# A change to a kernel

A Trainium2 kernel in Tile. Each change is traced through the code before it is run; then its result is given, and at the end why.

## The inputs

From the reference program:

~~~python
D_MODEL = 2048
BATCH = 1
SEQ = 512
DEPTH = 1
CHUNK = 64
D_MIX = D_MODEL
D_A = D_MIX // 2
D_B = D_MIX - D_A
GROUP_DIM = 64
N_GROUPS_A = D_A // GROUP_DIM
N_GROUPS_B = D_B // GROUP_DIM
CONV_A_WIDTH = 3
CONV_B_WIDTH = 31
D_IN = 3 * D_A + 2 * D_B
D_FF = 4 * D_MODEL
EPS = 1e-6
kernel_name = "hybrid_shortconv_conformer_conv_block"
_drawn_inputs = setup_inputs
def setup_inputs(seed: int = 0) -> dict:
    key = jax.random.key(seed)
    ks = jax.random.split(key, 16)
    f32 = jnp.float32
    def normal(k, shape, scale):
        return jax.random.normal(k, shape, f32) * scale
    def gain(k, n):
        return jnp.ones((DEPTH, n), f32) + normal(k, (DEPTH, n), 0.02)
    return {
        "x": normal(ks[0], (BATCH, SEQ, D_MODEL), 1.0),
        "mix_pre_gain": gain(ks[1], D_MODEL),
        "w_in": normal(ks[2], (DEPTH, D_MODEL, D_IN), D_MODEL ** -0.5),
        "conv_a_w": normal(ks[3], (DEPTH, CONV_A_WIDTH, D_A), CONV_A_WIDTH ** -0.5),
        "conv_b_w": normal(ks[4], (DEPTH, CONV_B_WIDTH, D_B), CONV_B_WIDTH ** -0.5),
        "conv_b_bias": normal(ks[5], (DEPTH, D_B), 0.02),
        "ln_b_gain": gain(ks[6], D_B),
        "ln_b_bias": normal(ks[7], (DEPTH, D_B), 0.02),
        "w_out": normal(ks[8], (DEPTH, D_MIX, D_MODEL), D_MIX ** -0.5),
        "mix_post_gain": gain(ks[9], D_MODEL),
        "mlp_pre_gain": gain(ks[10], D_MODEL),
        "w_up": normal(ks[11], (DEPTH, D_MODEL, D_FF), D_MODEL ** -0.5),
        "w_down": normal(ks[12], (DEPTH, D_FF, D_MODEL), D_FF ** -0.5),
        "mlp_post_gain": gain(ks[13], D_MODEL),
    }
def setup_inputs(seed=0):
    import zlib
    import numpy as np
    out = dict(_drawn_inputs(seed))
    spreads = {}
    factors = {'conv_b_bias': 3.24,
     'ln_b_gain': 5.826,
     'ln_b_bias': 7.285,
     'mix_post_gain': 3.732,
     'mlp_pre_gain': 13.362,
     'mlp_post_gain': 17.156}
    for name, (base, spread) in spreads.items():
        noise = np.random.default_rng([zlib.crc32(name.encode()), seed]).standard_normal(out[name].shape)
        drawn = base * np.exp(spread * noise) if base else spread * noise
        out[name] = __import__('jax').numpy.asarray(drawn.astype(out[name].dtype))
    for name, factor in factors.items():
        out[name] = (out[name] * factor).astype(out[name].dtype)
    return out
~~~

## The kernel

This version passes the check below.

~~~python
from collections import deque
from contextlib import ExitStack
import concourse.bass as bass
import concourse.tile as tile
from concourse import mybir
from concourse._compat import with_exitstack
F32 = mybir.dt.float32
F32R = mybir.dt.float32r
AF = mybir.ActivationFunctionType
ALU = mybir.AluOpType
P = 128
S = 512
TOK = S // 2
D = 2048
DA = 1024
FF = 8192
EPS = 1e-6
KT = D // P
HALF = KT // 2
WCOLS = HALF * P
TAPS_A = 3
TAPS_B = 31
NB = DA // P
N_UP = FF // P
CHUNK = HALF
N_CHUNK = N_UP // CHUNK
START = 4
UP_PLAIN = 8
MT_B, MT_C, MT_V, MT_VAL, MT_GATE = (i * NB for i in range(5))
_PAR = {}
_at = 0
for _name, _n in (
    ("mix_pre_gain", KT),
    ("conv_a_w", TAPS_A * NB),
    ("conv_b_w", TAPS_B * NB),
    ("conv_b_bias", NB),
    ("ln_b_gain", NB),
    ("ln_b_bias", NB),
    ("mix_post_gain", KT),
    ("mlp_pre_gain", KT),
    ("mlp_post_gain", KT),
):
    _PAR[_name] = _at
    _at += _n
N_PAR = _at
@with_exitstack
def encoder_block(ctx: ExitStack, tc: tile.TileContext, x, par, w_in, w_out, w_up, w_down, out):
    nc = tc.nc
    pool = lambda name, bufs, **kw: ctx.enter_context(tc.tile_pool(name=name, bufs=bufs, **kw))
    const = pool("const", 1)
    stats = pool("stats", 2)
    tmp = pool("tmp", 9)
    raws = pool("raws", 6)
    slots = pool("slots", 42)
    psum = pool("psum", 7, space=bass.MemoryType.PSUM)
    psum_stat = pool("psum_stat", 1, space=bass.MemoryType.PSUM)
    dram = pool("dram", 1, space=bass.MemoryType.DRAM)
    ctx.enter_context(tc.manual_schedule())
    serial = iter(range(1 << 20))
    new = lambda p, shape, dt, tag: p.tile(shape, dt, name=f"{tag}_{next(serial)}", tag=tag)
    scratch = lambda cols=S: new(tmp, [P, cols], F32, "tmp")
    slot = lambda shape, dt=F32: new(slots, shape, dt, "slot")
    bank = lambda cols=S: new(psum, [P, cols], F32, "bank")
    par_sb = const.tile([P, N_PAR], F32, name="par_sb")
    nc.scalar.dma_start(par_sb, par)
    col = lambda name, i: par_sb[:, _PAR[name] + i : _PAR[name] + i + 1]
    ones = const.tile([P, P], F32, name="ones")
    nc.gpsimd.memset(ones, 1.0)
    eps = const.tile([P, 1], F32, name="eps")
    nc.gpsimd.memset(eps, EPS)
    def split(value, hi, lo, gain=None):
        if gain is None:
            nc.scalar.activation(hi, value, AF.Copy)
            nc.vector.tensor_tensor(lo, value, hi.bitcast(F32), op=ALU.subtract)
        else:
            nc.scalar.activation(hi, value, AF.Copy, scale=gain)
            nc.vector.scalar_tensor_tensor(
                out=lo, in0=value, scalar=gain, in1=hi.bitcast(F32), op0=ALU.mult, op1=ALU.subtract
            )
    def split_pair(value, gain=None):
        t = slot([P, 2, S], F32R)
        split(value, t[:, 0, :], t[:, 1, :], gain)
        return t
    class Stationary:
        AHEAD = 6
        def __init__(self):
            self.sources, self.raw, self.jobs, self.high, self.parts = [], [], [], [], []
            self.taken = 0
        def source(self, ap):
            self.sources.append(ap)
            return len(self.sources) - 1
        def load(self, upto):
            while len(self.raw) < min(upto, len(self.sources)):
                t = new(raws, [P, WCOLS], F32, "raw")
                nc.sync.dma_start(t, self.sources[len(self.raw)])
                self.raw.append(t)
        def get(self, n):
            self.load(n + 1)
            return self.raw[n]
        def plain(self, ap):
            n = self.source(ap)
            self.jobs.append((lambda: self.get(n), n + 1))
        def strassen(self, l11, l12, l21, l22):
            n11, n21, n22, n12 = (self.source(a) for a in (l11, l21, l22, l12))
            s = {}
            def add(name, a, b, op=ALU.subtract):
                s[name] = slot([P, WCOLS])
                nc.vector.tensor_tensor(s[name], a, b, op=op)
            def p1():
                return self.get(n11)
            def p6():
                add("s1", self.get(n21), self.get(n22), ALU.add)
                add("s2", s["s1"], self.get(n11))
                return s["s2"]
            def p5():
                return s["s1"]
            def p2():
                return self.get(n12)
            def p7():
                add("s3", self.get(n11), self.get(n21))
                return s["s3"]
            def p4():
                add("s4", self.get(n12), s["s2"])
                return self.get(n22)
            def p3():
                return s["s4"]
            first = n11
            self.jobs += [
                (p1, 0), (p6, 0), (p5, 0), (p2, 0), (p7, first + 2), (p4, first + 4), (p3, first + 4)
            ]
        def prepare(self, upto):
            upto = min(upto, len(self.jobs))
            while len(self.parts) < upto:
                while len(self.high) < min(len(self.parts) + 2, len(self.jobs)):
                    value = self.jobs[len(self.high)][0]()
                    hi = slot([P, WCOLS], F32R)
                    nc.scalar.activation(hi, value, AF.Copy)
                    self.high.append((value, hi))
                value, hi = self.high[len(self.parts)]
                lo = slot([P, WCOLS], F32R)
                nc.vector.tensor_tensor(lo, value, hi.bitcast(F32), op=ALU.subtract)
                done = self.jobs[len(self.parts)][1]
                if done:
                    self.load(done + self.AHEAD)
                self.parts.append((hi, lo))
        def take(self, n, ahead):
            first = self.taken
            self.taken += n
            self.prepare(self.taken + ahead)
            got = self.parts[first : first + n]
            self.parts[first : first + n] = [None] * n
            return got
    W = Stationary()
    halves = lambda w: [w[:, h * WCOLS : (h + 1) * WCOLS] for h in range(2)]
    def plain_tiles(w, order, group=0):
        for h in range(2):
            for m in order[:group]:
                W.plain(halves(w[m])[h])
        for m in order[group:]:
            for h in halves(w[m]):
                W.plain(h)
    short = deque((j, m + j) for j in range(NB) for m in (MT_C, MT_V, MT_B))
    in_plan = []
    for j in range(NB):
        in_plan += [("b", j, MT_GATE + j), ("b", j, MT_VAL + j)]
        if j > 0:
            in_plan += [("a", *short.popleft()) for _ in range(2)]
    in_plan += [("a", *s) for s in short]
    plain_tiles(w_in, [m for _, _, m in in_plan], START)
    plain_tiles(w_out, list(range(KT)), START)
    plain_tiles(w_up, list(range(UP_PLAIN)), START)
    for m in range(UP_PLAIN, N_UP, 2):
        W.strassen(*halves(w_up[m]), *halves(w_up[m + 1]))
    for c in range(N_CHUNK - 1):
        for m in range(KT):
            W.plain(w_down[c, m])
    for _ in range(2):
        for m in range(KT):
            W.plain(w_down[N_CHUNK - 1, m])
    def products(ps, blocks, first=True, last=True):
        todo = []
        for (shi, slo), (mhi, mlo) in blocks:
            todo += [(shi, mlo), (slo, mhi)]
        todo += [(shi, mhi) for (shi, _), (mhi, _) in blocks]
        for n, (s, m) in enumerate(todo):
            nc.tensor.matmul(ps, s, m, start=first and n == 0, stop=last and n == len(todo) - 1)
    def block(part, b):
        return tuple(w[:, b * P : (b + 1) * P] for w in part)
    def both(pair, cols=slice(0, S)):
        return pair[:, 0, cols], pair[:, 1, cols]
    def full_tile(parts, moving):
        ps = bank()
        products(ps, [(block(parts[k // HALF], k % HALF), both(moving[k])) for k in range(KT)])
        return ps
    def k_major(n, make_moving):
        pss = [bank() for _ in range(n)]
        for k in range(KT):
            h, b = divmod(k, HALF)
            if b == 0:
                parts = W.take(n, 0)
            mhi, mlo = both(make_moving(k))
            for ps, part in zip(pss, parts):
                hi, lo = block(part, b)
                nc.tensor.matmul(ps, hi, mlo, start=k == 0, stop=False)
                nc.tensor.matmul(ps, lo, mhi, start=False, stop=False)
                nc.tensor.matmul(ps, hi, mhi, start=False, stop=k == KT - 1)
        return pss
    def column_sums(tiles, cols=S):
        ps = new(psum_stat, [P, S], F32, "sums")
        for n, t in enumerate(tiles):
            nc.tensor.matmul(ps[:, :cols], ones, t, start=n == 0, stop=n == len(tiles) - 1)
        return ps[:, :cols]
    def inverse_root(ps, count, cols=S):
        y, v = scratch(cols), scratch(cols)
        nc.scalar.activation(y, ps, AF.Abs_reciprocal_sqrt, scale=1.0 / count, bias=eps)
        nc.vector.tensor_scalar(
            out=v, in0=ps, scalar1=1.0 / count, scalar2=EPS, op0=ALU.mult, op1=ALU.add
        )
        nc.vector.scalar_tensor_tensor(out=v, in0=v, scalar=-0.5, in1=y, op0=ALU.mult, op1=ALU.mult)
        nc.vector.tensor_tensor(v, v, y, op=ALU.mult)
        r = new(stats, [P, cols], F32, "rstd")
        nc.vector.scalar_tensor_tensor(out=r, in0=v, scalar=1.5, in1=y, op0=ALU.add, op1=ALU.mult)
        return r
    class Sum:
        def __init__(self, cols=S):
            self.total, self.cols = None, cols
        def add(self, t):
            if self.total is None:
                self.total = new(stats, [P, self.cols], F32, "sum")
                nc.gpsimd.tensor_copy(self.total, t)
            else:
                nc.gpsimd.tensor_tensor(self.total, self.total, t, op=ALU.add)
        def square(self, t):
            sq = scratch(self.cols)
            nc.scalar.activation(sq, t, AF.Square)
            return sq
        def add_square(self, t):
            self.add(self.square(t))
    background = deque()
    def pump(n):
        done = 0
        while background and done < n:
            alone, f = background[0]
            if alone and done:
                break
            background.popleft()
            f()
            done += 1
            if alone:
                break
    xs = {}
    def load_x(upto):
        for k in range(len(xs), min(upto, KT)):
            xs[k] = scratch()
            nc.sync.dma_start(xs[k], x[:, k * S : (k + 1) * S])
    x_sum = Sum()
    def mixer_input(k):
        load_x(k + 4)
        t = split_pair(xs[k], col("mix_pre_gain", k))
        x_sum.add_square(xs[k])
        u.append(t)
        return t
    load_x(1)
    W.load(2)
    load_x(2)
    u = []
    pss = k_major(START, mixer_input)
    half_par = const.tile([P, (TAPS_B + 2) * NB], F32, name="half_par")
    half = {}
    for name, at, n in (
        ("conv_b_w", 0, TAPS_B * NB), ("ln_b_gain", TAPS_B * NB, NB), ("ln_b_bias", (TAPS_B + 1) * NB, NB)
    ):
        nc.vector.tensor_scalar(
            out=half_par[:, at : at + n], in0=par_sb[:, _PAR[name] : _PAR[name] + n],
            scalar1=0.5, scalar2=None, op0=ALU.mult,
        )
        half[name] = at
    half_col = lambda name, i: half_par[:, half[name] + i : half[name] + i + 1]
    conv_b, conv_sum = [], Sum()
    norm = {}
    def glu(j, ps_gate, ps_val):
        g = slot([P, TAPS_B - 1 + S])
        nc.gpsimd.memset(g[:, : TAPS_B - 1], 0.0)
        t, v = scratch(), scratch()
        nc.vector.tensor_tensor(t, ps_gate, norm["x"], op=ALU.mult)
        nc.scalar.activation(t, t, AF.Tanh, scale=0.5)
        nc.vector.tensor_tensor(v, ps_val, norm["x"], op=ALU.mult)
        nc.vector.scalar_tensor_tensor(
            out=g[:, TAPS_B - 1 :], in0=t, scalar=1.0, in1=v, op0=ALU.add, op1=ALU.mult
        )
        if j % 2 == 0:
            norm["conv"] = slot([P, 2, S])
        acc = norm["conv"][:, j % 2, :]
        conv_b.append(acc)
        def tap(k):
            w = half_col("conv_b_w", k * NB + j)
            if k == 0:
                nc.vector.tensor_scalar(
                    out=acc, in0=g[:, :S], scalar1=w, scalar2=col("conv_b_bias", j),
                    op0=ALU.mult, op1=ALU.add,
                )
            else:
                nc.vector.scalar_tensor_tensor(
                    out=acc, in0=g[:, k : k + S], scalar=w, in1=acc, op0=ALU.mult, op1=ALU.add
                )
        for k in range(TAPS_B):
            background.append((False, lambda k=k: tap(k)))
        background.append((False, lambda: conv_sum.add(acc)))
    mixed = [None] * KT
    def short_conv(j, ps_c, ps_v, ps_b):
        r = norm["x"]
        c, v = scratch(), scratch()
        nc.vector.tensor_tensor(c, ps_c, r, op=ALU.mult)
        nc.vector.tensor_tensor(v, ps_v, r, op=ALU.mult)
        cv = slot([P, TAPS_A - 1 + S])
        nc.gpsimd.memset(cv[:, : TAPS_A - 1], 0.0)
        nc.vector.tensor_tensor(cv[:, TAPS_A - 1 :], c, v, op=ALU.mult)
        t = scratch()
        w = lambda k: col("conv_a_w", k * NB + j)
        nc.vector.tensor_scalar(out=t, in0=cv[:, :S], scalar1=w(0), scalar2=None, op0=ALU.mult)
        for k in range(1, TAPS_A):
            nc.vector.scalar_tensor_tensor(
                out=t, in0=cv[:, k : k + S], scalar=w(k), in1=t, op0=ALU.mult, op1=ALU.add
            )
        b = scratch()
        nc.vector.tensor_tensor(b, ps_b, r, op=ALU.mult)
        nc.vector.tensor_tensor(b, b, t, op=ALU.mult)
        mixed[j] = split_pair(b)
    ln_sum = Sum()
    def ln_mean():
        norm["mean"] = column_sums([conv_sum.total])
    def ln_center(j):
        t = conv_b[j]
        nc.vector.scalar_tensor_tensor(
            out=t, in0=norm["mean"], scalar=-1.0 / DA, in1=t, op0=ALU.mult, op1=ALU.add
        )
        ln_sum.add_square(t)
    def ln_var():
        norm["var"] = column_sums([ln_sum.total])
    def ln_root():
        norm["ln"] = inverse_root(norm["var"], DA)
    def ln_scale(j):
        t = conv_b[j]
        nc.vector.tensor_tensor(t, t, norm["ln"], op=ALU.mult)
        nc.scalar.activation(
            t, t, AF.Identity, scale=half_col("ln_b_gain", j), bias=half_col("ln_b_bias", j)
        )
        th = scratch()
        nc.scalar.activation(th, t, AF.Tanh)
        nc.vector.scalar_tensor_tensor(out=t, in0=th, scalar=1.0, in1=t, op0=ALU.add, op1=ALU.mult)
        mixed[NB + j] = split_pair(t)
    def layer_norm():
        background.append((True, ln_mean))
        for j in range(NB):
            background.append((False, lambda j=j: ln_center(j)))
        background.append((True, ln_var))
        background.append((False, ln_root))
        for j in range(NB):
            background.append((False, lambda j=j: ln_scale(j)))
    def x_norm():
        norm["x"] = inverse_root(column_sums([x_sum.total]), D)
    held = {"a": [], "b": []}
    evacuate = [x_norm] + [
        lambda j=j: glu(j, pss[2 * j], pss[2 * j + 1]) for j in range(START // 2)
    ]
    for n, (kind, j, m) in enumerate(in_plan[START:]):
        parts = W.take(2, 2)
        if n > 0:
            for f in evacuate:
                f()
            evacuate = []
        ps = full_tile(parts, u)
        if n == 0:
            for f in evacuate:
                f()
            evacuate = []
        held[kind].append(ps)
        if len(held[kind]) == (2 if kind == "b" else 3):
            evacuate.append(
                lambda f=glu if kind == "b" else short_conv, j=j, a=held[kind]: f(j, *a)
            )
            held[kind] = []
            if kind == "b" and j == NB - 1:
                evacuate.append(layer_norm)
        pump(9)
    last_short = evacuate
    o, o_sum = [None] * KT, Sum()
    def keep_output(m, ps):
        if m % 2 == 0:
            norm["o"] = slot([P, 2, S])
        o[m] = norm["o"][:, m % 2, :]
        nc.scalar.activation(o[m], ps, AF.Copy)
        sq = o_sum.square(ps)
        if m < KT - 1:
            o_sum.add(sq)
        return sq
    def mixed_input(k):
        if k == 0:
            for f in last_short:
                f()
        while mixed[k] is None:
            pump(1)
        if k < NB:
            pump(3)
        return mixed[k]
    pss = k_major(START, mixed_input)
    evacuate = [lambda m=m, ps=ps: keep_output(m, ps) for m, ps in enumerate(pss)]
    for m in range(START, KT):
        parts = W.take(2, 2)
        for f in evacuate:
            f()
        ps = full_tile(parts, mixed)
        evacuate = [lambda m=m, ps=ps: keep_output(m, ps)]
    last_sq = evacuate[0]()
    xr = []
    for k in range(0, KT, 2):
        t = slot([P, 2, S])
        nc.sync.dma_start(t, x[:, k * S : (k + 2) * S].rearrange("p (a b) -> p a b", a=2))
        xr.append(t)
    rstd_o = inverse_root(column_sums([o_sum.total, last_sq]), D)
    h_dram = dram.tile([P, KT * S], F32, name="h_dram")
    h_sum = Sum()
    lower, upper = slice(0, TOK), slice(TOK, S)
    mlp_in = []
    def mlp_input(k):
        h, t = xr[k // 2][:, k % 2, :], o[k]
        nc.vector.tensor_tensor(t, t, rstd_o, op=ALU.mult)
        nc.vector.scalar_tensor_tensor(
            out=h, in0=t, scalar=col("mix_post_gain", k), in1=h, op0=ALU.mult, op1=ALU.add
        )
        nc.scalar.activation(o[k], h, AF.Copy, scale=col("mlp_pre_gain", k))
        mlp_in.append(split_pair(o[k]))
        nc.scalar.dma_start(h_dram[:, k * S : (k + 1) * S], h)
        h_sum.add_square(h)
        return mlp_in[k]
    z_dram = dram.tile([P, N_UP * S], F32, name="z_dram")
    def relu_squared(m, value, out):
        nc.scalar.activation(out, value, AF.Relu)
        nc.scalar.activation(out, out, AF.Square)
        nc.scalar.dma_start(z_dram[:, m * S : (m + 1) * S], out)
    def h_norm():
        r = inverse_root(column_sums([h_sum.total]), D)
        nc.vector.tensor_tensor(r, r, r, op=ALU.mult)
        norm["h squared"] = r
    add = lambda out, a, b, op=ALU.add: nc.vector.tensor_tensor(out, a, b, op=op)
    t12, t3, t4 = [], [], []
    def right_sums(i):
        even, odd = o[2 * i], o[2 * i + 1]
        if i % 2 == 0:
            t3.append(slot([P, 4, TOK], F32R))
        if i % 4 == 0:
            t4.append(slot([P, 4, TOK]))
        s12, s3 = scratch(), scratch(TOK)
        add(s12[:, lower], even[:, upper], even[:, lower], ALU.subtract)
        add(s12[:, upper], odd[:, upper], s12[:, lower], ALU.subtract)
        add(s3, odd[:, upper], even[:, upper], ALU.subtract)
        add(t4[i // 4][:, i % 4, :], s12[:, upper], odd[:, lower], ALU.subtract)
        t12.append(split_pair(s12))
        split(s3, t3[i // 2][:, i % 2 * 2, :], t3[i // 2][:, i % 2 * 2 + 1, :])
    def last_right_sum(i):
        split(t4[i // 4][:, i % 4, :], *both(mlp_in[2 * i], upper))
    right_factor = {
        "r11": lambda i: both(mlp_in[2 * i], lower),
        "r21": lambda i: both(mlp_in[2 * i + 1], lower),
        "r22": lambda i: both(mlp_in[2 * i + 1], upper),
        "t1": lambda i: both(t12[i], lower),
        "t2": lambda i: both(t12[i], upper),
        "t3": lambda i: (t3[i // 2][:, i % 2 * 2, :], t3[i // 2][:, i % 2 * 2 + 1, :]),
        "t4": lambda i: both(mlp_in[2 * i], upper),
    }
    pending = deque()
    def run_pending():
        while pending:
            pending.popleft()()
    pss = k_major(START, mlp_input)
    late = [h_norm] + [lambda m=m, ps=ps: relu_squared(m, ps, scratch()) for m, ps in enumerate(pss)]
    for m in range(START, UP_PLAIN):
        parts = W.take(2, 2)
        run_pending()
        ps = full_tile(parts, mlp_in)
        pending.extend(late)
        late = []
        pending.append(lambda m=m, ps=ps: relu_squared(m, ps, scratch()))
        n = HALF // (UP_PLAIN - START)
        for i in range((m - START) * n, (m - START + 1) * n):
            right_sums(i)
    late_sums = deque(range(HALF))
    def product(name):
        (part,) = W.take(1, 3)
        run_pending()
        for _ in range(2):
            if late_sums:
                last_right_sum(late_sums.popleft())
        ps = bank(TOK)
        products(ps, [(block(part, i), right_factor[name](i)) for i in range(HALF)])
        return ps
    def evacuate(f, *args):
        pending.append(lambda: f(*args))
    for m in range(UP_PLAIN, N_UP, 2):
        c1, c2 = scratch(), scratch()
        p1, u = scratch(TOK), scratch(TOK)
        evacuate(nc.scalar.activation, p1, product("r11"), AF.Copy)
        evacuate(add, u, p1, product("t2"))
        p5 = product("t1")
        evacuate(add, c1[:, upper], u, p5)
        evacuate(add, c1[:, lower], p1, product("r21"))
        evacuate(add, u, u, product("t3"))
        evacuate(add, c2[:, upper], u, p5)
        evacuate(add, c2[:, lower], u, product("t4"), ALU.subtract)
        evacuate(relu_squared, m + 1, c2, c2)
        evacuate(add, c1[:, upper], c1[:, upper], product("r22"))
        evacuate(relu_squared, m, c1, c1)
    acc = []
    z, z_raw = {}, {}
    def load_z(k):
        z_raw[k] = scratch()
        nc.sync.dma_start(z_raw[k], z_dram[:, k * S : (k + 1) * S])
    def scale_z(k):
        add(z_raw[k], z_raw[k], norm["h squared"], ALU.mult)
    def split_z(k):
        z[k] = split_pair(z_raw.pop(k))
    def accumulate(c, m, ps, cols):
        if c == 0:
            if m % 2 == 0:
                norm["acc"] = slot([P, 2, S])
            acc.append(norm["acc"][:, m % 2, :])
            nc.scalar.activation(acc[m], ps, AF.Copy)
        else:
            add(acc[m][:, cols], acc[m][:, cols], ps)
    def down_tile(c, m, cols=slice(0, S)):
        (part,) = W.take(1, 3)
        run_pending()
        ps = bank(cols.stop - cols.start)
        products(ps, [(block(part, i), both(z[c * CHUNK + i], cols)) for i in range(CHUNK)])
        pending.append(lambda: accumulate(c, m, ps, cols))
    for k in range(2):
        load_z(k)
    for k in range(CHUNK):
        if k + 2 < CHUNK:
            load_z(k + 2)
        scale_z(k)
        split_z(k)
    for c in range(N_CHUNK - 1):
        for m in range(KT):
            down_tile(c, m)
            k = (c + 1) * CHUNK + m // 2
            if m % 2 == 0:
                load_z(k)
                if m > 0:
                    split_z(k - 1)
            else:
                scale_z(k)
        split_z((c + 2) * CHUNK - 1)
    h_back = {}
    def finish(cols, z_sum, last_sq):
        r = inverse_root(column_sums([z_sum.total, last_sq], TOK), D, TOK)
        for m in range(KT):
            def one(m=m):
                t, h = acc[m][:, cols], h_back[m]
                add(t, t, r, ALU.mult)
                nc.vector.scalar_tensor_tensor(
                    out=h[:, cols], in0=t, scalar=col("mlp_post_gain", m), in1=h[:, cols],
                    op0=ALU.mult, op1=ALU.add,
                )
                nc.sync.dma_start(out[:, m * S + cols.start : m * S + cols.stop], h[:, cols])
            yield one
    todo = deque()
    for n, cols in enumerate((lower, upper)):
        z_sum = Sum(TOK)
        for m in range(KT):
            down_tile(N_CHUNK - 1, m, cols)
            if n == 0:
                if m % 2 == 0:
                    pair = slot([P, 2, S])
                    nc.sync.dma_start(
                        pair, h_dram[:, m * S : (m + 2) * S].rearrange("p (a b) -> p a b", a=2)
                    )
                h_back[m] = pair[:, m % 2, :]
            if m < KT - 1:
                pending.append(lambda m=m, s=z_sum, cols=cols: s.add_square(acc[m][:, cols]))
            if todo and m > 0:
                pending.append(todo.popleft())
        run_pending()
        sq = z_sum.square(acc[KT - 1][:, cols])
        steps = finish(cols, z_sum, sq)
        todo.extend(steps)
        if n == 1:
            while todo:
                todo.popleft()()
def _blocks(w, k_order):
    k, m = w.shape
    w = w.reshape(k // P, P, m // P, P)[k_order]
    return w.transpose(2, 1, 0, 3).reshape(m // P, P, len(k_order) * P)
def _channels(v):
    return v.reshape(-1, P).T
def kernel(**inputs):
    import numpy as np
    import concourse.bacc as bacc
    from concourse.bass_utils import run_bass_kernel_spmd
    a = {k: np.asarray(v) for k, v in inputs.items()}
    natural = list(range(KT))
    even_odd = natural[0::2] + natural[1::2]
    w_up, w_down = a["w_up"][0], a["w_down"][0]
    arrays = {
        "x_in": a["x"][0].T.reshape(KT, P, S).transpose(1, 0, 2).reshape(P, KT * S),
        "par_in": np.concatenate([_channels(a[name][0]) for name in _PAR], axis=1),
        "w_in_in": _blocks(a["w_in"][0], natural),
        "w_out_in": _blocks(a["w_out"][0], natural),
        "w_up_in": np.concatenate(
            [
                _blocks(w_up[:, : UP_PLAIN * P], natural),
                _blocks(w_up[:, UP_PLAIN * P :], even_odd),
            ]
        ),
        "w_down_in": np.stack(
            [
                _blocks(w_down, list(range(c * CHUNK, (c + 1) * CHUNK)))
                for c in range(N_CHUNK)
            ]
        ),
    }
    arrays = {k: np.ascontiguousarray(v) for k, v in arrays.items()}
    nc = bacc.Bacc("TRN2", target_bir_lowering=False, num_devices=1, dynamic_dma_scratch_size=1024)
    args = [nc.dram_tensor(k, v.shape, F32, kind="ExternalInput").ap() for k, v in arrays.items()]
    args.append(nc.dram_tensor("h_out", (P, KT * S), F32, kind="ExternalOutput").ap())
    with tile.TileContext(nc) as tc:
        encoder_block(tc, *args)
    r = run_bass_kernel_spmd(nc, [arrays], core_ids=[0])
    got = r.results[0]["h_out"]
    return got.reshape(P, KT, S).transpose(2, 1, 0).reshape(1, S, D)
~~~

## The check

Each version is built for the chip and then run in the instruction-level simulator with its race detector on. The run must end, and the outputs must be finite and agree with the reference within bounds. A version can fail by a data race, a semaphore race, a deadlock, NaN or inf, wrong values, a read of memory that it has not written, or a refusal by the build. The simulator fills memory that was never written with NaN and refuses most reads of bytes that still belong to an earlier tile. Tile gives a tile its slot at its first write; tiles of one tag take their slots in the order in which the code first writes them, while other ready work may be reordered; a deadlock over slots is found when the kernel is built.

## Change 1, to the kernel above

~~~diff
--- before.py
+++ after.py
@@ -62,7 +62,7 @@
     slot = lambda shape, dt=F32: new(slots, shape, dt, "slot")
     bank = lambda cols=S: new(psum, [P, cols], F32, "bank")
     par_sb = const.tile([P, N_PAR], F32, name="par_sb")
-    nc.scalar.dma_start(par_sb, par)
+    nc.scalar.dma_start(par_sb[:, :KT], par[:, :KT])
     col = lambda name, i: par_sb[:, _PAR[name] + i : _PAR[name] + i + 1]
     ones = const.tile([P, P], F32, name="ones")
     nc.gpsimd.memset(ones, 1.0)
@@ -82,8 +82,8 @@
         split(value, t[:, 0, :], t[:, 1, :], gain)
         return t
     class Stationary:
-        AHEAD = 6
         def __init__(self):
+            self.ahead = 1
             self.sources, self.raw, self.jobs, self.high, self.parts = [], [], [], [], []
             self.taken = 0
         def source(self, ap):
@@ -97,6 +97,22 @@
         def get(self, n):
             self.load(n + 1)
             return self.raw[n]
+        def pieces(self, count):
+            assert not self.raw and not self.parts
+            for n in range(count):
+                self.raw.append(new(raws, [P, WCOLS], F32, "raw"))
+                self.high.append(None)
+                self.parts.append((slot([P, WCOLS], F32R), slot([P, WCOLS], F32R)))
+            raw, parts = list(self.raw), list(self.parts)
+            def load(i):
+                c = slice(i * 2 * P, (i + 1) * 2 * P)
+                for n in range(count):
+                    nc.sync.dma_start(raw[n][:, c], self.sources[n][:, c])
+            def cut(i):
+                c = slice(i * 2 * P, (i + 1) * 2 * P)
+                for n in range(count):
+                    split(raw[n][:, c], *(t[:, c] for t in parts[n]))
+            return load, cut
         def plain(self, ap):
             n = self.source(ap)
             self.jobs.append((lambda: self.get(n), n + 1))
@@ -141,7 +157,7 @@
                 nc.vector.tensor_tensor(lo, value, hi.bitcast(F32), op=ALU.subtract)
                 done = self.jobs[len(self.parts)][1]
                 if done:
-                    self.load(done + self.AHEAD)
+                    self.load(done + self.ahead)
                 self.parts.append((hi, lo))
         def take(self, n, ahead):
             first = self.taken
@@ -159,13 +175,8 @@
         for m in order[group:]:
             for h in halves(w[m]):
                 W.plain(h)
-    short = deque((j, m + j) for j in range(NB) for m in (MT_C, MT_V, MT_B))
-    in_plan = []
-    for j in range(NB):
-        in_plan += [("b", j, MT_GATE + j), ("b", j, MT_VAL + j)]
-        if j > 0:
-            in_plan += [("a", *short.popleft()) for _ in range(2)]
-    in_plan += [("a", *s) for s in short]
+    in_plan = [("b", j, m + j) for j in range(NB) for m in (MT_GATE, MT_VAL)]
+    in_plan += [("a", j, m + j) for j in range(NB) for m in (MT_C, MT_V, MT_B)]
     plain_tiles(w_in, [m for _, _, m in in_plan], START)
     plain_tiles(w_out, list(range(KT)), START)
     plain_tiles(w_up, list(range(UP_PLAIN)), START)
@@ -198,6 +209,8 @@
             h, b = divmod(k, HALF)
             if b == 0:
                 parts = W.take(n, 0)
+            if HALF // 2 <= b and b - HALF // 2 < n:
+                W.prepare(W.taken + b - HALF // 2 + 1)
             mhi, mlo = both(make_moving(k))
             for ps, part in zip(pss, parts):
                 hi, lo = block(part, b)
@@ -236,35 +249,47 @@
             return sq
         def add_square(self, t):
             self.add(self.square(t))
-    background = deque()
+    chains = [deque() for _ in range(3)]
+    norm_steps = deque()
     def pump(n):
-        done = 0
-        while background and done < n:
-            alone, f = background[0]
-            if alone and done:
-                break
-            background.popleft()
-            f()
-            done += 1
-            if alone:
-                break
+        while n > 0:
+            ready = [c for c in chains if c]
+            for c in ready:
+                c.popleft()()
+            n -= len(ready)
+            if not any(chains[:2]) and norm_steps and not norm_steps[0][0]:
+                norm_steps.popleft()[1]()
+                n -= 3
+            elif not ready:
+                return
+    def pump_sums():
+        if not any(chains[:2]) and norm_steps and norm_steps[0][0]:
+            norm_steps.popleft()[1]()
     xs = {}
     def load_x(upto):
         for k in range(len(xs), min(upto, KT)):
             xs[k] = scratch()
             nc.sync.dma_start(xs[k], x[:, k * S : (k + 1) * S])
     x_sum = Sum()
+    load_pieces, cut_pieces = W.pieces(START)
     def mixer_input(k):
-        load_x(k + 4)
+        if k % 2 == 0 and k < HALF:
+            cut_pieces(k // 2)
+        load_x(k + 6)
         t = split_pair(xs[k], col("mix_pre_gain", k))
         x_sum.add_square(xs[k])
         u.append(t)
         return t
-    load_x(1)
-    W.load(2)
-    load_x(2)
+    for i in range(HALF // 2):
+        load_x(min(2 * i + 1, 5))
+        load_pieces(i)
+        load_x(min(2 * i + 2, 5))
+    nc.scalar.dma_start(par_sb[:, KT:], par[:, KT:])
+    W.load(START + 2)
     u = []
     pss = k_major(START, mixer_input)
+    W.ahead = 6
+    x_sums = column_sums([x_sum.total])
     half_par = const.tile([P, (TAPS_B + 2) * NB], F32, name="half_par")
     half = {}
     for name, at, n in (
@@ -303,29 +328,32 @@
                 nc.vector.scalar_tensor_tensor(
                     out=acc, in0=g[:, k : k + S], scalar=w, in1=acc, op0=ALU.mult, op1=ALU.add
                 )
-        for k in range(TAPS_B):
-            background.append((False, lambda k=k: tap(k)))
-        background.append((False, lambda: conv_sum.add(acc)))
+        chains[j % 2].extend((lambda k=k: tap(k)) for k in range(TAPS_B))
+        chains[j % 2].append(lambda: conv_sum.add(acc))
     mixed = [None] * KT
     def short_conv(j, ps_c, ps_v, ps_b):
         r = norm["x"]
-        c, v = scratch(), scratch()
-        nc.vector.tensor_tensor(c, ps_c, r, op=ALU.mult)
-        nc.vector.tensor_tensor(v, ps_v, r, op=ALU.mult)
+        c, v, b, t = (scratch() for _ in range(4))
         cv = slot([P, TAPS_A - 1 + S])
         nc.gpsimd.memset(cv[:, : TAPS_A - 1], 0.0)
-        nc.vector.tensor_tensor(cv[:, TAPS_A - 1 :], c, v, op=ALU.mult)
-        t = scratch()
-        w = lambda k: col("conv_a_w", k * NB + j)
-        nc.vector.tensor_scalar(out=t, in0=cv[:, :S], scalar1=w(0), scalar2=None, op0=ALU.mult)
-        for k in range(1, TAPS_A):
-            nc.vector.scalar_tensor_tensor(
-                out=t, in0=cv[:, k : k + S], scalar=w(k), in1=t, op0=ALU.mult, op1=ALU.add
-            )
-        b = scratch()
-        nc.vector.tensor_tensor(b, ps_b, r, op=ALU.mult)
-        nc.vector.tensor_tensor(b, b, t, op=ALU.mult)
-        mixed[j] = split_pair(b)
+        for to, ps in ((c, ps_c), (v, ps_v), (b, ps_b)):
+            nc.vector.tensor_tensor(to, ps, r, op=ALU.mult)
+        def tap(k):
+            w = col("conv_a_w", k * NB + j)
+            if k == 0:
+                nc.vector.tensor_scalar(
+                    out=t, in0=cv[:, :S], scalar1=w, scalar2=None, op0=ALU.mult
+                )
+            else:
+                nc.vector.scalar_tensor_tensor(
+                    out=t, in0=cv[:, k : k + S], scalar=w, in1=t, op0=ALU.mult, op1=ALU.add
+                )
+        def finish():
+            mixed[j] = split_pair(b)
+        chains[2].append(lambda: nc.vector.tensor_tensor(cv[:, TAPS_A - 1 :], c, v, op=ALU.mult))
+        chains[2].extend((lambda k=k: tap(k)) for k in range(TAPS_A))
+        chains[2].append(lambda: nc.vector.tensor_tensor(b, b, t, op=ALU.mult))
+        chains[2].append(finish)
     ln_sum = Sum()
     def ln_mean():
         norm["mean"] = column_sums([conv_sum.total])
@@ -350,30 +378,24 @@
         nc.vector.scalar_tensor_tensor(out=t, in0=th, scalar=1.0, in1=t, op0=ALU.add, op1=ALU.mult)
         mixed[NB + j] = split_pair(t)
     def layer_norm():
-        background.append((True, ln_mean))
-        for j in range(NB):
-            background.append((False, lambda j=j: ln_center(j)))
-        background.append((True, ln_var))
-        background.append((False, ln_root))
-        for j in range(NB):
-            background.append((False, lambda j=j: ln_scale(j)))
+        norm_steps.append((True, ln_mean))
+        norm_steps.extend((False, lambda j=j: ln_center(j)) for j in range(NB))
+        norm_steps.append((True, ln_var))
+        norm_steps.append((False, ln_root))
+        norm_steps.extend((False, lambda j=j: ln_scale(j)) for j in range(NB))
     def x_norm():
-        norm["x"] = inverse_root(column_sums([x_sum.total]), D)
+        norm["x"] = inverse_root(x_sums, D)
     held = {"a": [], "b": []}
     evacuate = [x_norm] + [
         lambda j=j: glu(j, pss[2 * j], pss[2 * j + 1]) for j in range(START // 2)
     ]
-    for n, (kind, j, m) in enumerate(in_plan[START:]):
+    for kind, j, m in in_plan[START:]:
         parts = W.take(2, 2)
-        if n > 0:
-            for f in evacuate:
-                f()
-            evacuate = []
+        for f in evacuate:
+            f()
+        evacuate = []
+        pump_sums()
         ps = full_tile(parts, u)
-        if n == 0:
-            for f in evacuate:
-                f()
-            evacuate = []
         held[kind].append(ps)
         if len(held[kind]) == (2 if kind == "b" else 3):
             evacuate.append(
@@ -382,7 +404,7 @@
             held[kind] = []
             if kind == "b" and j == NB - 1:
                 evacuate.append(layer_norm)
-        pump(9)
+        pump(10)
     last_short = evacuate
     o, o_sum = [None] * KT, Sum()
     def keep_output(m, ps):
@@ -400,8 +422,6 @@
                 f()
         while mixed[k] is None:
             pump(1)
-        if k < NB:
-            pump(3)
         return mixed[k]
     pss = k_major(START, mixed_input)
     evacuate = [lambda m=m, ps=ps: keep_output(m, ps) for m, ps in enumerate(pss)]
~~~

### Trace

1. Hunks in order.
 - `par_sb` is loaded in two DMAs, columns `:KT` first and `KT:` later.
 - `AHEAD` becomes `self.ahead`, 1 and then 6. This touches tag "raw", 6 buffers.
 - `pieces` fills raws 0..3 and eight "slot" tiles in 256-column pieces.
 - `in_plan` puts all 16 "b" entries first, then 24 "a" entries.
 - `k_major` calls `W.prepare` early when b is 4..7.
 - `background` becomes three `chains` plus `norm_steps`, with `pump` and `pump_sums`.
 - x is loaded up to k+6, tag "tmp", 9 buffers.
 - `x_sums` is formed right after the first `k_major`, tag "sums", 1 bank.
 - `short_conv` is deferred through `chains[2]`.
 - The evacuation at n == 0 now precedes the matmuls; `pump(9)` becomes `pump(10)`; `pump(3)` in `mixed_input` goes.

2. par_sb. `mix_pre_gain` is at offset 0 with KT = 16 columns, and it is the only parameter read inside the first `k_major`. `half_par`, `conv_a_w` and `conv_b_bias` are read after `nc.scalar.dma_start(par_sb[:, KT:], par[:, KT:])` in the code, and Tile tracks that write. Every column has a writer.

3. Pieces, contents. Sources 0..3 are half 0 of the four START tiles, because `plain_tiles` emits `order[:group]` per half. `parts[0:4]` therefore match `take(4, 0)`. `cut_pieces(k // 2)` runs at k = 0, 2, 4, 6 and covers blocks 2i and 2i+1. It is called by `make_moving(k)`, ahead of the matmuls of that k. Block 7 is written at k = 6. `high` receives four `None`, so jobs 4 onward line up. The operands are SBUF F32 and F32R, as `split` already used.

4. Do the raws cycle? Raws 0..3 stay needed until cut 3 at k = 6, and `W.load(6)` takes the last two buffers.
 - k = 4: `prepare(5)` makes hi of 4 and 5 and lo of 4, then `load(5+1)` adds nothing.
 - k = 5: `prepare(6)` makes hi of 6, so raw 6 takes raw 4's buffer, whose last read (lo 4) is earlier. `load(7)` adds nothing.
 - k = 6: raw 7 takes raw 5's buffer, read last at k = 5. `load(8)` adds nothing, and then cut 3 frees 0..3.
 - k = 7: raw 8 has room.
 Each wait points to an earlier instruction. With `ahead` 6, part p loads up to raw p+6 while p+1..p+6 are held, which is six.

5. tmp with x. At k, xs[k]..xs[k+5] are held, six, plus squares. Would a strict ring of nine block? sq[k] would then want xs[k+1]'s place. Slots come from a free pool, though: `u` holds 16 "slot" tiles while many short-lived ones turn over in the same tag, which a ring could not serve. Six plus a square fits nine.

6. x_sums. The one "sums" bank is read by `x_norm` in iteration 0. The next user is `ln_mean`, much later. `x_sum.total` has all 16 squares by then. In iteration 0 the four `pss` banks are read before the fifth bank is written, and the peak stays within 7.

7. Does `norm_steps` get stuck? `pump` never runs a step marked True, and `mixed_input` calls only `pump`, so an unfinished `ln_mean` or `ln_var` would spin the build. Counting:
 - Iteration 0 adds 32 steps to each of chains 0 and 1. glu 2..7 arrive at iterations 2, 4, ..., 12. Five rounds per iteration leave 128 − 65 = 63 in each after iteration 12, and 53 after 14; neither ran empty before.
 - short_conv 0..6 arrive at 15, 18, ..., 33 with 6 steps each. Three iterations give 4 + 4 + 5 = 13 rounds, so 40, 27, 14, 1 remain after 17, 20, 23, 26.
 - Iteration 27 empties all three; `pump` meets the True head and returns once nothing is ready.
 - Iteration 28: `pump_sums` runs `ln_mean`, then four centers. Iteration 29: four more. Iteration 30: `ln_var`, root, scales 0 and 1. Iteration 31: scales 2..4. Iteration 32: scales 5..7.
 All finish before the 36 iterations end. `short_conv(7)` is called at k == 0, and its six steps are run by `pump(1)` at k = 7.

8. Values of the deferred steps. `tap` defaults bind k, while `acc`, `g`, `c`, `v`, `b`, `t` and `cv` belong to one call. Each chain is FIFO, so tap 0 writes before tap 1 reads. `conv_sum` has eight adds before `ln_mean`, since both chains are empty. `ln_sum` has eight before `ln_var`. The "sums" bank of the mean is last read by center 7, ahead of `ln_var`.

9. "slot" count, limit 42. Steady W use is 4 parts plus one hi, 9.
 - k = 7: W 17 + u 8 = 25. k = 15: 17 + 16 = 33.
 - Iteration 12: u 16 + W 9 + conv pairs 4 + g tiles at most 6 = 35.
 - Iteration 30: 16 + 9 + mixed 7 + conv 4 + cv 1 = 37. Iteration 32, scale 7: 16 + 9 + 14 + 1 = 40. Iteration 33: 16 + 9 + 14 + cv 1 = 40, then mixed[6] brings 15 with cv released.
 - Output projection: W 17 + mixed 16 = 33.

10. The MLP `k_major` is the tightest, since early `prepare` adds eight there. o has 8 pairs and xr 8 pairs, released pair by pair.
 - k = 7: W 17 + mlp_in 8 + xr 5 + o 8 = 38.
 - k = 12: 11 + 13 + 2 + 8 = 34. k = 14: 15 + 15 + 1 + 8 = 39.
 - k = 15: 17 + 16 + 1 + 8 = 42.
 Is anything else alive in the tag? `mixed` ended with the last output tile, `t12`, `t3` and `t4` start later, and the jobs up to this part's hi are plain, so no Strassen sums exist. Exactly 42 are held; the last allocation reuses a slot whose readers all lie earlier, xr pair 6 included. The next `take(2, 2)` finds its 4 parts ready.

11. Other tags. tmp at iteration 30: c, v, b, t, the root's y and v, and th, seven at most. "rstd" holds norm x and ln, two; rstd_o comes after both. "sum" holds at most two. At the end of `in_plan`, three banks plus four for the output `k_major` make seven, and the three are read at k == 0 before its first matmul. Tile sizes are unchanged, so SBUF space is too.

12. Engines. The moved operations keep engine and memory; GpSimd touches only SBUF. The Trainium skill's PSUM page bars GpSimd from PSUM, and `conv_sum.add` and `ln_sum` read SBUF tiles.

13. Weighing. No fault was found. The riskiest new access is the write of `mlp_in[15]` with 42 slots held, closed by `xr` pair 6 having been read last at k = 13. Next are raws 6 and 7, closed by lo 4 and lo 5. The forecast is that the version passes, with the remaining doubt in the exact-fit slot count.

Verdict before the run: it passes the check (chance of passing: 87 in 100).

### Result

The version passed the check.

## Why change 1 passed

A near version deadlocked:

~~~text
DeadlockException: Deadlock detected!
Tile raw_40_238 (needed by I-239, InstDMACopy from kernel.py::95) is waiting for a slot of tag 'raw' of pool 'raws' (bufs=6); all of that tag's slots are held by raw_0_86, raw_18_127, raw_39_236, raw_3_89, raw_6_92, raw_9_95.
If the tiles on a line above must be live at the same time, raise bufs= for their tag or give some of them another tag.
  line 645, in kernel: with tile.TileContext(nc) as tc:
~~~

From that version to this one:

~~~diff
--- before.py
+++ after.py
@@ -83,6 +83,6 @@
         return t
     class Stationary:
-        AHEAD = 6
         def __init__(self):
+            self.ahead = 1
             self.sources, self.raw, self.jobs, self.high, self.parts = [], [], [], [], []
             self.taken = 0
@@ -158,5 +158,5 @@
                 done = self.jobs[len(self.parts)][1]
                 if done:
-                    self.load(done + self.AHEAD)
+                    self.load(done + self.ahead)
                 self.parts.append((hi, lo))
         def take(self, n, ahead):
@@ -289,4 +289,5 @@
     u = []
     pss = k_major(START, mixer_input)
+    W.ahead = 6
     x_sums = column_sums([x_sum.total])
     half_par = const.tile([P, (TAPS_B + 2) * NB], F32, name="half_par")
~~~

The tightest place is the "raw" tag in the first `k_major`. `pieces` fills four of its six buffers, and they are read until `cut_pieces(3)` at k = 6. `W.load(START + 2)` fills the other two with sources 4 and 5. The new early `W.prepare` starts at k = 4.

With `self.ahead = 1`, k = 4 calls `load(5 + 1)`, which adds nothing. Raw 6 is requested at k = 5, after the low part of 4 was emitted. Raw 7 is requested at k = 6, after the low part of 5. Each takes a buffer whose last reader stands earlier. `W.ahead = 6` comes only after this `k_major`.

The near version calls `load(5 + 6)` at k = 4. Counting the serial numbers, `raw_0`, `raw_3`, `raw_6` and `raw_9` are the pieces, `raw_18` is source 5 and `raw_39` is source 6, in source 4's buffer. `raw_40`, source 7, finds all six held. Source 5's low part is emitted at k = 5, source 6's later still, and the last cut comes at k = 6, all after the request.

The rule comes from the message and the task's text: a tile needs a free slot of its tag at its first write, and the build finds the cycle.

On a chip. No chip run of this version is shown, and a pass in the simulator leaves that open.

The trace in hindsight. The forecast was right. Step 4 decided it: it walks k = 4 to 7 with `load(5+1)`, sees that the loads ahead add nothing while the pieces are held, and names the low parts of 4 and 5 as the readers that free the buffers. The near version's message confirms that place. Step 13 ranks the exact fit of 42 "slot" tiles first and the raws second; the near run failed at the raws. The pass settles the doubt about the 42 tiles, and that `norm_steps` does not stop the build.

To carry over. When some buffers of a prefetch tag are pinned by a staged load and a prepare is moved earlier, count at each trip the tiles held against the load-ahead distance, and check that every new request follows the last reader of the buffer it takes.
